# A change to a kernel

A Trainium2 kernel in Tile. Each change is traced through the code before it is run; then its result is given, and at the end why.

## The inputs

From the reference program:

~~~python
D_MODEL = 1024
BATCH = 1
SEQ = 1024
DEPTH = 1
HEAD_DIM = 64
DIFF_HEADS = 4
DIFF_WIDTH = DIFF_HEADS * 2 * HEAD_DIM
NSA_HEADS = 8
NSA_KV_HEADS = 2
NSA_GROUP = NSA_HEADS // NSA_KV_HEADS
NSA_WIDTH = NSA_HEADS * HEAD_DIM
NSA_KV_WIDTH = NSA_KV_HEADS * HEAD_DIM
CMP_BLOCK = 32
CMP_STRIDE = 16
CMP_HIDDEN = 128
SEL_BLOCK = 64
SEL_TOPN = 16
WINDOW = 512
N_GATES = 3 * NSA_HEADS
Q_BLOCK = 128
SEL_Q_BLOCK = 32
MIX_WIDTH = DIFF_WIDTH + NSA_WIDTH
D_FF = -(-8 * D_MODEL // (3 * 256)) * 256
N_ALIBI = DIFF_HEADS + NSA_HEADS
LN_EPS = 1e-5
RMS_EPS = 1e-5
NEG_INF = -1e30
DEEPNORM_ALPHA = (2.0 * DEPTH) ** 0.25
DEEPNORM_BETA = (8.0 * DEPTH) ** -0.25
OFF_DQ = 0
OFF_DK = OFF_DQ + DIFF_WIDTH
OFF_DV = OFF_DK + DIFF_WIDTH
OFF_NQ = OFF_DV + DIFF_WIDTH
OFF_CK = OFF_NQ + NSA_WIDTH
OFF_CV = OFF_CK + NSA_KV_WIDTH
OFF_SK = OFF_CV + NSA_KV_WIDTH
OFF_SV = OFF_SK + NSA_KV_WIDTH
OFF_WK = OFF_SV + NSA_KV_WIDTH
OFF_WV = OFF_WK + NSA_KV_WIDTH
N_IN = OFF_G + N_GATES
~~~

The reference program's inputs, by name, type and shape:

~~~text
x: float32 [1, 1024, 1024]
w_in: float32 [1, 1024, 2840]
diff_lq1: float32 [1, 64]
diff_lk1: float32 [1, 64]
diff_lq2: float32 [1, 64]
diff_lk2: float32 [1, 64]
diff_subln_g: float32 [1, 128]
cmp_pe_k: float32 [1, 32, 64]
cmp_w1_k: float32 [1, 2048, 128]
cmp_w2_k: float32 [1, 128, 64]
cmp_pe_v: float32 [1, 32, 64]
cmp_w1_v: float32 [1, 2048, 128]
cmp_w2_v: float32 [1, 128, 64]
w_out: float32 [1, 1024, 1024]
ln1_g: float32 [1, 1024]
ln1_b: float32 [1, 1024]
w_gate: float32 [1, 1024, 2816]
w_up: float32 [1, 1024, 2816]
w_down: float32 [1, 2816, 1024]
ln2_g: float32 [1, 1024]
ln2_b: float32 [1, 1024]
~~~

## The kernel

This version passes the check below. Parts that the changes do not touch are left out, as marked.

~~~python
import math
from contextlib import ExitStack
import numpy as np
import concourse.bass as bass
import concourse.tile as tile
from concourse import mybir
from concourse.masks import make_identity
from concourse._compat import with_exitstack
F32 = mybir.dt.float32
F32R = mybir.dt.float32r
AF = mybir.ActivationFunctionType
ALU = mybir.AluOpType
AX = mybir.AxisListType
P = 128
T = 1024
DM = 1024
NB = T // P
KT = DM // P
DFF = 2816
NF = DFF // P
NCMP = 63
NC = NCMP + 1
WIN_BLOCKS = 5
FILL_LATER = 2000
BIG = 1.0e30
ALPHA = float(np.float32(2.0 ** 0.25))
LAM_INIT = 0.8 - 0.6 * math.exp(-0.3 * 0)
SLOPES = [float(v) for v in (2.0 ** (-8.0 * (np.arange(12) + 1) / 12)).astype(np.float32)]
EPS = 1e-5
@with_exitstack
def layer_kernel(ctx: ExitStack, tc: tile.TileContext, xT, x, w_t, w_vg, w_dv, lam_in, subln,
                 pe, w1, w2, w_out, ln1, w_gate, w_up, w_down, ln2, out):
    nc = tc.nc
    const = ctx.enter_context(tc.tile_pool(name="const", bufs=1))
    big = ctx.enter_context(tc.tile_pool(name="big", bufs=8))
    slots = ctx.enter_context(tc.tile_pool(name="slots", bufs=1))
    psum = ctx.enter_context(tc.tile_pool(name="psum", bufs=1, space=bass.MemoryType.PSUM))
    dram = ctx.enter_context(tc.tile_pool(name="dram", bufs=1, space=bass.MemoryType.DRAM))
    def ps_s():
        return psum.tile([P, 512], F32, tag="S", name="psS", bufs=2)
    def ps_t():
        return psum.tile([P, 512], F32, tag="T", name="psT", bufs=3)
    def ps_o():
        return psum.tile([P, 512], F32, tag="O", name="psO", bufs=1)
    def ps_m():
        return psum.tile([P, 512], F32, tag="M", name="psM", bufs=2)
    def slot(n, dt=F32R, wide=False):
        w = 1024 + NC if n in (0, 6) else 1024
        t = slots.tile([P, w], dt, tag=f"slot{n}", name=f"slot{n}", bufs=1)
        return t if wide or w == 1024 else t[:, :1024]
    def w_tile(dt=F32R):
        return slots.tile([P, 1024], dt, tag="w", name="w", bufs=5)
    mix_d = dram.tile([NB, P, KT, P], F32, name="mix_d")
    wo_d = dram.tile([2, 4, P, 1024], F32, name="wo_d")
    x1_d = dram.tile([NB, P, DM], F32, name="x1_d")
    a_d = dram.tile([NF // 2, 7, P, 512], F32, name="a_d")
    t_d = dram.tile([NF // 2, 7, P, 512], F32, name="t_d")
    def split(src, hi, lo, l_eng="dve"):
        nc.scalar.copy(hi, src)
        eng = nc.vector if l_eng == "dve" else nc.gpsimd
        eng.tensor_sub(lo, src, hi.bitcast(F32))
    def load_split(src, hi, lo, n=1024, l_eng="dve", land=None, pieces=1):
        raw = land or w_tile(F32)
        for k in range(pieces):
            cs = slice(k * n // pieces, (k + 1) * n // pieces)
            nc.sync.dma_start(raw[:, cs], src[:, cs])
            split(raw[:, cs], hi[:, cs], lo[:, cs], l_eng)
        return hi, lo
    def load_split_here(src, hi, lo, l_eng="dve", order=(0,)):
        n = 1024 // len(order)
        for k in order:
            raw = lo[:, k * n:(k + 1) * n].bitcast(F32)
            nc.sync.dma_start(raw, src[:, k * n:(k + 1) * n])
            split(raw, hi[:, k * n:(k + 1) * n], lo[:, k * n:(k + 1) * n], l_eng)
        return hi, lo
    def w_tiles():
        lo = w_tile()
        return w_tile(), lo
    def big_tile(dt=F32R):
        return big.tile([P, 2, 1024], dt, tag="big", name="big")
    def big_tiles():
        t = big_tile()
        return [t[:, 0, :], t[:, 1, :]]
    def mm3(acc, ah, al, bh, bl, first, last, more=False):
        nc.tensor.matmul(acc, lhsT=ah, rhs=bh, start=first, stop=False, skip_group_check=more)
        nc.tensor.matmul(acc, lhsT=ah, rhs=bl, start=False, stop=False, skip_group_check=more)
        nc.tensor.matmul(acc, lhsT=al, rhs=bh, start=False, stop=last, skip_group_check=more)
    ident = const.tile([P, P], F32, name="ident")
    make_identity(nc, ident)
    mhalf = const.tile([P, 8], F32, name="mhalf")
    nc.gpsimd.memset(mhalf, -0.5)
    def rsqrt(dst, src, eng=nc.gpsimd):
        n = src.shape[-1]
        eng.tensor_scalar(dst, src, EPS, None, op0=ALU.add)
        nc.gpsimd.tensor_tensor(dst, dst, mhalf[:, :n], op=ALU.pow)
    xs = {}
    def load_x(hf, kp, pieces=1):
        xs[hf, kp] = load_split(xT[hf, kp], *big_tiles(), land=slot((0, 1, 6, 7)[kp], F32), pieces=pieces)
    def x_at(k, t0, n):
        hf, c = divmod(t0, 512)
        c += (k % 2) * 512
        return [v[:, c:c + n] for v in xs[hf, k // 2]]
    with ExitStack() as ctx_a:
        pa = ctx_a.enter_context(tc.tile_pool(name="pa", bufs=1))
        def small(shape, tag, bufs, dt=F32):
            return pa.tile(shape, dt, tag=tag, name=tag, bufs=bufs)
        def proj_rows(parts, n, i, ps, mm3=mm3):
            for wh, wl, k0, nk in parts:
                for kk in range(nk):
                    k = k0 + kk
                    mm3(ps[:, :n], *x_at(k, i * P, P), wh[:, kk * n:(kk + 1) * n], wl[:, kk * n:(kk + 1) * n],
                        k == 0, k == KT - 1)
                    yield 0.33
        def move(dst, src):
            nc.sync.dma_start(dst.bitcast(F32), src.bitcast(F32))
        def evac_k(out):
            def f(hf, ps):
                cs = slice(hf * 512, (hf + 1) * 512)
                for g in range(2):
                    own = slice(g * 64, g * 64 + 64)
                    other = slice(64 - g * 64, 128 - g * 64)
                    nc.scalar.copy(out[g][own, cs], ps[own])
                    nc.vector.tensor_sub(out[g][other, cs], ps[own], out[g][own, cs].bitcast(F32))
            return f
        def evac_q(q, scale, ps):
            nc.scalar.activation(q[0][:, 0:512], ps, AF.Copy, scale=scale)
            nc.vector.scalar_tensor_tensor(q[0][:, 512:1024], ps, scale, q[0][:, 0:512].bitcast(F32),
                                           op0=ALU.mult, op1=ALU.subtract)
            move(q[1][0:64, :], q[0][64:128, :])
            move(q[1][64:128, :], q[0][64:128, :])
            move(q[0][64:128, :], q[0][0:64, :])
        w2s = const.tile([P, 2, 64], F32, name="w2s")
        pes = const.tile([P, 2, 16], F32, name="pes")
        vcc = [const.tile([P, P], F32R, name=f"vcc{g}") for g in range(2)]
# ... lines 135 to 180 left out
        def evac_c(A):
            def f(hf, ps):
                for g in range(2):
                    src = ps[g * 64:g * 64 + 64]
                    c0 = hf * 512
                    nc.scalar.copy(A[g][0:64, c0:c0 + 512], src)
                    if hf == 0:
                        nc.vector.tensor_copy(A[g][64:128, 0:511], src[:, 1:512])
                    else:
                        nc.vector.tensor_copy(A[g][64:128, 511:1023], src)
            return f
        dsel = pa.tile([P, 1024], F32, tag="dsel", name="dsel", bufs=1)
        dwin = pa.tile([P, 640], F32, tag="dwin", name="dwin", bufs=1)
        dcmp = pa.tile([P, NC + 56], F32, tag="dcmp", name="dcmp", bufs=1)
        qscale = pa.tile([P, 12], F32, tag="qscale", name="qscale", bufs=1)
        valid = pa.tile([P, 8], F32, tag="valid", name="valid", bufs=1)
        lam = pa.tile([P, 4], F32, tag="lam", name="lam", bufs=1)
        g08 = pa.tile([P, 1], F32, tag="g08", name="g08", bufs=1)
        gates = pa.tile([P, 8, 24], F32, tag="gates", name="gates", bufs=1)
# ... lines 200 to 231 left out
        def q_of(qt, i, a):
            q = qt[1 + i // 4][a]
            c = (i % 4) * P
            return q[:, c:c + P], q[:, 512 + c:512 + c + P]
        def streamed(cols, n=1):
            return n * max(0.105, cols / 2400 + 0.0125)
        def row_ops(cols, n):
            return n * 0.24 + 0.00104 * cols
        marks, passed = [], [None]
        def proj_mm3(*args):
            n = passed[0]
            if n is None or len(marks) <= n:
                mm3(*args)
            else:
                with tc.issue_after(marks[-1 - n]):
                    mm3(*args)
        def scores(q, k, k0, width, dist, slope, m, t, cmp=None):
# ... lines 249 to 253 left out
            for h in range(n):
# ... lines 255 to 264 left out
                m1 = m if h == n - 1 else pa.tile([P, 1], F32, tag="m0", name="m0", bufs=4)
# ... lines 266 to 270 left out
        def t_tiles(width):
            if width <= 512:
                t = pa.tile([P, 1024], F32, tag="t", name="t", bufs=6)
                return [t[:, 0:512], t[:, 512:1024]]
            return [pa.tile([P, 1024], F32, tag="t", name="t", bufs=6) for _ in range(2)]
        def exps(t, width, m, r):
            nc.scalar.activation(t[:, :width], t[:, :width], AF.Exp, bias=m, scale=-1.0, accum_out=r)
        def pt_tile(dt=F32R):
            return pa.tile([P, 1024], dt, tag="pt", name="pt", bufs=3)
        def transposed_whole(srcs):
            tp = ps_t()
            for n, s in enumerate(srcs):
                nc.tensor.transpose(tp[:, n * P:(n + 1) * P], s, ident)
            w = len(srcs) * P
            pt = pt_tile(F32)
            nc.scalar.copy(pt[:, :w], tp[:, :w])
            return pt
        def transposed(srcs, rows=P):
            tp = ps_t()
            for n, s in enumerate(srcs):
                nc.tensor.transpose(tp[:rows, n * P:(n + 1) * P], s, ident)
            w = len(srcs) * P
            pt = pt_tile().rearrange("p (h n) -> p h n", h=2)
            if rows == P:
                split(tp[:, :w], pt[:, 0, :w], pt[:, 1, :w])
            else:
                nc.scalar.copy(pt[0:rows, 0, :w], tp[0:rows, :w])
                nc.vector.tensor_sub(pt[rows:2 * rows, 0, :w], tp[0:rows, :w], pt[0:rows, 0, :w].bitcast(F32))
            return pt
        def nsa_units(p, qt, K, V):
# ... lines 301 to 304 left out
            def make(i, kind):
# ... lines 306 to 309 left out
                def front():
# ... lines 311 to 314 left out
                    if kind == 0:
                        pc = pa.tile([P, 2, NC], F32, tag="pc", name="pc", bufs=3)
# ... lines 317 to 427 left out
        def proj_steps(w, hf, done):
            ps = ps_m()
            for k in range(KT):
                ks = slice(k * P, (k + 1) * P)
                proj_mm3(ps, w[0][:, ks], w[1][:, ks], *x_at(k, hf * 512, 512), k == 0, k == KT - 1)
                yield 0.65
            done(hf, ps)
        def k_fill(n, where, out, halves=(0, 1)):
            def steps():
                if 0 in halves:
                    out.extend([slot(m) for m in where])
                    out.append(load_split(w_t[n], *w_tiles(), l_eng="pool", pieces=2))
                for hf in halves:
                    yield from proj_steps(out[2], hf, evac_k(out))
                    there.add((n, hf))
            return steps, 5.2 * len(halves)
        def q_tile():
            return pa.tile([P, 1024], F32R, tag="q", name="q", bufs=4)
        def q_fill(n, hf, qt, tiles=w_tiles):
            def steps():
                if hf == 0:
                    qt.append(load_split(w_t[n], *tiles(), l_eng="pool", pieces=2))
                w = qt[0]
                def done(_, ps):
                    q = [q_tile() for _ in range(2)]
                    evac_q(q, qscale[:, n - 4:n - 3], ps)
                    qt.append(q)
                yield from proj_steps(w, hf, done)
                there.add((n, hf))
            return steps, 5.2
        dv_parts = {}
        def dv_fill(pair, where, out, blocks, tiles):
            def steps():
                if pair not in dv_parts:
                    dv_parts[pair] = [(*load_split(w_dv[pair, :, kk, :], *tiles(kk), l_eng="pool", pieces=2), 4 * kk, 4)
                                      for kk in range(2)]
                parts = dv_parts[pair]
                for i in blocks:
                    if i % 4 == 0:
                        out.append(slot(where[i // 4], F32))
                    ps = ps_m()
                    yield from proj_rows(parts, 256, i, ps, proj_mm3)
                    nc.scalar.copy(out[i // 4][:, (i % 4) * 256:(i % 4 + 1) * 256], ps[:, :256])
                    there.add(("v", pair, i))
            return steps, 2.61 * len(blocks)
        acc, wo, lnp = [None] * NB, {}, []
        def wo_copy(nh):
            def steps():
                for kp in range(KT // 2):
                    nc.sync.dma_start(wo_d[nh, kp], w_out[nh, kp])
                    yield 0.0
            return steps, 0.0
        def wo_fill(nh):
            def steps():
                for kp in range(KT // 2):
                    wo[nh, kp] = load_split_here(wo_d[nh, kp], *big_tiles(), l_eng="pool", order=(0, 1))
                yield 0.0
            return steps, 0.0
        mix_rows = {}
        def out_start(i):
            acc[i] = slot((8, 9, 10, 11, 4, 2, 3, 5)[i], F32)
            nc.sync.dma_start(acc[i], x[i * P:(i + 1) * P, :])
            mix_rows[i] = load_split_here(mix_d[i].rearrange("p k t -> p (k t)"), *w_tiles(),
                                           "dve" if i < 4 else "pool", order=(1, 0))
        def out_half(i, nh, ps):
            m = mix_rows[i]
            cs = slice(nh * 512, (nh + 1) * 512)
            for k in (4, 5, 6, 7, 0, 1, 2, 3):
                ks = slice(k * P, (k + 1) * P)
                ws = slice((k % 2) * 512, (k % 2 + 1) * 512)
                w = wo[nh, k // 2]
                mm3(ps, m[0][:, ks], m[1][:, ks], w[0][:, ws], w[1][:, ws], k == 4, k == 3)
                yield 0.65
            nc.vector.scalar_tensor_tensor(acc[i][:, cs], acc[i][:, cs], ALPHA, ps, op0=ALU.mult, op1=ALU.add)
        def norm1(i, **kw):
            layer_norm(acc[i], **kw)
            nc.sync.dma_start(x1_d[i], acc[i])
        def out_fill(i, normed):
            def steps():
                out_start(i)
                for nh in range(2):
                    yield from out_half(i, nh, ps_m())
                if normed:
                    norm1(i)
            return steps, 10.4
        def norm_params(src, after=None):
            lnp[:] = [slot(0, F32), slot(1, F32)]
            if after is not None:
                not_before(after, *lnp)
            for n in range(2):
                nc.sync.dma_start(lnp[n], src[n].unsqueeze(0).to_broadcast([P, DM]))
        def layer_norm(y, store=None, vector_only=False, st=None):
            if st is None:
                st = norm_stats(y, None, 1)
                norm_stats(y, st, 0)
            mv = const.tile([P, 4], F32, tag="mv", name="mv", bufs=2)
            nc.vector.bn_aggr(mv[:, 0:2], st)
            rsqrt(mv[:, 2:3], mv[:, 1:2], nc.vector if vector_only else nc.gpsimd)
            if vector_only:
                for hf in range(2):
                    cs = slice(hf * 512, (hf + 1) * 512)
                    nc.vector.scalar_tensor_tensor(y[:, cs], y[:, cs], mv[:, 0:1], lnp[0][:, cs],
                                                   op0=ALU.subtract, op1=ALU.mult)
                    nc.vector.scalar_tensor_tensor(y[:, cs], y[:, cs], mv[:, 2:3], lnp[1][:, cs],
                                                   op0=ALU.mult, op1=ALU.add)
                    if store is not None:
                        nc.sync.dma_start(store[:, cs], y[:, cs])
                return
            nc.vector.tensor_scalar(mv[:, 3:4], mv[:, 0:1], mv[:, 2:3], -1.0, op0=ALU.mult, op1=ALU.mult)
            nc.scalar.activation(y, y, AF.Identity, bias=mv[:, 3:4], scale=mv[:, 2:3])
            nc.gpsimd.tensor_mul(y, y, lnp[0])
            nc.vector.tensor_add(y, y, lnp[1])
            if store is not None:
                nc.sync.dma_start(store, y)
        def norm_stats(y, st, hf):
            if st is None:
                st = const.tile([P, 2, 6], F32, tag="st", name="st", bufs=4)
            nc.vector.bn_stats(st[:, hf, :], y[:, hf * 512:(hf + 1) * 512])
            return st
        def ln_fill(rows):
            def steps():
                norm_params(ln1)
                for i in rows:
                    norm1(i)
                yield 0.0
            return steps, 0.0
        def t_tile(dt=F32R):
            return pa.tile([P, 1024], dt, tag="t", name="t", bufs=6)
        warm = ps_o()
        for _ in range(8):
            nc.tensor.matmul(warm[:, :P], lhsT=ident, rhs=ident, start=True, stop=True)
        xs[0, 0], raw_x = big_tiles(), slot(0, F32)
        w3 = [w_tiles(), w_tiles(), (t_tile(), t_tile())]
        raw_w = [w_tile(F32), slot(8, F32), slot(9, F32)]
        def piece(src, raw, t, k, l_eng="dve"):
            cs = slice(k * 512, (k + 1) * 512)
            nc.sync.dma_start(raw[:, cs], src[:, cs])
            split(raw[:, cs], t[0][:, cs], t[1][:, cs], l_eng)
        piece(xT[0, 0], raw_x, xs[0, 0], 0)
        for n in range(3):
            piece(w_t[n], raw_w[n], w3[n], 0)
        piece(xT[0, 0], raw_x, xs[0, 0], 1)
        load_x(0, 1, 2)
        for n in range(3):
            piece(w_t[n], raw_w[n], w3[n], 1, "pool" if n else "dve")
        for hf in range(2):
            for kp in range(KT // 2):
                if hf or kp > 1:
                    load_x(hf, kp)
        nc.sync.dma_start(w2s, w2)
        nc.sync.dma_start(pes, pe)
        masks()
        A = [[t_tile(F32) for _ in range(2)] for _ in range(2)]
        KC, K = [slot(0, wide=True)], []
        K.append([KC[0][:, NC:], slot(1)])
        evacs = (evac_c(A[0]), evac_c(A[1]), evac_k(K[0]))
        for hf in range(2):
            ps3 = [f() for f in (ps_s, ps_m, ps_t)]
            for k in range(KT):
                ks = slice(k * P, (k + 1) * P)
                for n in range(3):
                    mm3(ps3[n], w3[n][0][:, ks], w3[n][1][:, ks], *x_at(k, hf * 512, 512), k == 0, k == KT - 1)
            for n in range(3):
                evacs[n](hf, ps3[n])
        qn = [[] for _ in range(4)]
        qd = [[] for _ in range(4)]
        kd = [[] for _ in range(4)]
        vd = [[], []]
        first_q = q_fill(4, 0, qn[0], lambda: [q_tile(), q_tile()])[0]()
        next(first_q)
        vg_parts = []
        for k0, nk in ((0, 3), (3, 3), (6, 2)):
            n = nk * 280
            hi, lo = w_tiles() if k0 == 6 else [slot(8 + 2 * (k0 // 3) + a) for a in range(2)]
            load_split(w_vg[:, k0 * 280:k0 * 280 + n], hi, lo, n)
            vg_parts.append((hi, lo, k0, nk))
        for _ in first_q:
            pass
        gelu = [compress(c, A[c]) for c in range(2)]
        KC.append(slot(6, wide=True))
        K.append([KC[1][:, NC:], slot(7)])
        V = [[slot(n) for n in sl] for sl in ((2, 3), (4, 5))]
        def vg_row(i, ps, mm3=mm3):
            yield from proj_rows(vg_parts, 280, i, ps, mm3)
            for n in range(4):
                kind, g = divmod(n, 2)
                dst = V[kind][g][:, i * P:(i + 1) * P]
                split(ps[:, n * 64:(n + 1) * 64], dst[:, 0:64], dst[:, 64:128])
            row = gates[:, i, :]
            nc.scalar.activation(row, ps[:, 256:280], AF.Exp, scale=-1.0)
            nc.vector.tensor_scalar(row, row, 1.0, None, op0=ALU.add)
            nc.vector.reciprocal(row, row)
            if i == 0:
                nc.vector.tensor_scalar(row[:, 0:24:3], row[:, 0:24:3], valid[:, 0:1], None, op0=ALU.mult)
            there.add(("vg", i))
        def vg_fill(i):
            return lambda: vg_row(i, ps_m(), proj_mm3), 3.1
        for i in range(3):
            for _ in vg_row(i, ps_t()):
                pass
        for c in range(2):
            compress_out(c, gelu[c])
        made = {}
        def nsa(p, blocks):
            if ("nsa", p) not in made:
                made["nsa", p] = nsa_units(p, qn[p], [KC[p // 2], K[p // 2][1]], [V[0][p // 2], V[1][p // 2]])
            return [(*u, {(4 + p, i // 4)} | {(3, hf) for hf in range(i // 4 + 1) if p > 1}
                     | {("vg", j) for j in range(i + 1)})
                    for i in blocks for u in made["nsa", p][2 * i:2 * i + 2]]
        def diff(h, blocks):
            if h not in made:
                made[h] = diff_units(h, qd[h], kd[h], vd[h // 2])
            return [(*made[h][i], {(8 + 2 * h, i // 4)} | {(9 + 2 * h, hf) for hf in range(i // 4 + 1)}
                     | {("v", h // 2, j) for j in range(i + 1)}) for i in blocks]
        def qf(p, hf):
            return q_fill(4 + p, hf, qn[p])
        def kf(hf):
            return k_fill(3, (), K[1], (hf,))
        def qdf(h, hf, tiles=w_tiles):
            return q_fill(8 + 2 * h, hf, qd[h], tiles)
        def kdf(h, hf):
            return k_fill(9 + 2 * h, ((0, 1), (2, 4))[h % 2], kd[h], (hf,))
        def dvf(pair, blocks):
            tiles = [lambda kk: w_tiles(), lambda kk: [slot(n) for n in ((10, 11), (3, 5))[kk]]][pair]
            return dv_fill(pair, ((8, 9), (6, 7))[pair], vd[pair], blocks, tiles)
        held = []
        def finish_held():
            while held:
                held.pop(0)()
        def held_fill():
            def steps():
                tc.cur_priority -= FILL_LATER
                held.extend(late)
                late.clear()
                finish_held()
                tc.cur_priority += FILL_LATER
                yield 0.0
            return steps, 0.0, {("row", h, 0) for h in range(4)}
        phases = [
            ([(nsa, 0, (2, 1, 0, 3, 4, 5, 6, 7))],
             [vg_fill(3), vg_fill(4), qf(0, 1), vg_fill(5), vg_fill(6), vg_fill(7), qf(1, 0), kf(0), kf(1)],
             2, 1, 80, 8),
            ([(nsa, 1, range(8))],
             [qf(1, 1), wo_copy(0), dvf(0, range(8)), qf(2, 0)], 2, 1, 80, 8),
            ([(nsa, 2, range(7))],
             [qf(2, 1), kdf(0, 0), wo_copy(1), qf(3, 0), kdf(0, 1)], 2, 1, 60, 8),
            ([(nsa, 2, (7,)), (nsa, 3, (1, 0, 2, 3, 5, 4, 6, 7))],
             [qf(3, 1), qdf(0, 0), kdf(1, 0), kdf(1, 1)], 2, 1, 60, 8),
            ([(diff, 0, (2, 1, 0, 3, 5, 4, 6, 7))],
             [qdf(0, 1), qdf(1, 0), dvf(1, range(4))], 1, 1.25, 200, None),
            ([(diff, 1, range(8))],
             [qdf(1, 1), kdf(2, 0), qdf(2, 0), kdf(2, 1)], 1, 1.4, 60, None),
            ([(diff, 2, range(4))],
             [kdf(3, 0), kdf(3, 1), qdf(3, 0)], 2, 1.25, 130, None),
            ([(diff, 3, range(4))],
             [qdf(2, 1), dvf(1, range(4, 8))], 2, 1.25, 60, None),
            ([(diff, 2, (4, 7, 6, 5))],
             [wo_fill(0), qdf(3, 1), wo_fill(1), held_fill(), out_fill(0, False), out_fill(1, False)], 2, 1.25, 40, None),
            ([(diff, 3, range(4, 8))],
             [ln_fill((0, 1)), out_fill(2, True), out_fill(3, True)], 2, 0.9, 60, None),
        ]
        pending = []
        def finish_unit(pump, later):
            held.extend(late)
            late.clear()
            if pending:
                back, work = pending.pop(0)
                tc.cur_priority += later
                back(lambda part: pump and pump(part, work))
                tc.cur_priority -= later
            finish_held()
        for parts, fillers, look, ahead, later, passed[0] in phases:
            units = [u for make, head, blocks in parts for u in make(head, blocks)]
            beside = [p[1] for p in pending] + [u[2] for u in units][:-look]
            given = sum(f[1] for f in fillers)
            even = (given + sum(pe for pe, _ in beside)) / sum(dve for _, dve in beside)
            share = lambda w: max(0.2, even * w[1] - w[0])
            rate = given / sum(map(share, beside)) * ahead
            queue = [(f[0], f[2] if len(f) > 2 else set()) for f in fillers]
            run = {"gen": None, "spent": 0.0, "due": 0.0}
            def step():
                if run["gen"] is None:
                    if not queue or not queue[0][1] <= there:
                        return False
                    run["gen"] = queue.pop(0)[0]()
                tc.cur_priority += FILL_LATER
                c = next(run["gen"], None)
                tc.cur_priority -= FILL_LATER
                if c is None:
                    run["gen"] = None
                else:
                    run["spent"] += c
                return True
            def pump(part, work):
                while run["spent"] < run["due"] + part * share(work) * rate and step():
                    pass
                if part > 0.999:
                    run["due"] += share(work) * rate
            for front, back, work, needs in units:
                while not needs <= there:
                    assert step()
                    while run["gen"]:
                        step()
                front()
                pending.append((back, work))
                while len(pending) > look:
                    finish_unit(pump, later)
            while step():
                pass
        while pending or late:
            finish_unit(None, 60)
    pb = ctx.enter_context(tc.tile_pool(name="pb", bufs=1, reuse_waits="tile"))
    LO, HI = slice(0, 512), slice(512, 1024)
    def x_tile(name):
        return [pb.tile([P, 4, 512], F32R, tag=name, name=name)]
    def x_big():
        return [big_tile().rearrange("p a (b n) -> p (a b) n", n=512)]
    def x_slots(n):
        return [w_tile().rearrange("p (k n) -> p k n", n=512) for _ in range(n)]
    X = {n: (x_tile(f"x{n}h"), x_tile(f"x{n}l")) for n in ("11", "21")}
    def x_put(name, i, rows):
        tp = ps_t()
        for k in range(4):
            nc.tensor.transpose(tp[:, k * P:(k + 1) * P], rows[:, k * P:(k + 1) * P], ident)
        src = tp.rearrange("p (k t) -> p k t", t=P)
        h, l = X[name]
        n = 4 // len(h)
        cs = slice((i % 4) * P, (i % 4 + 1) * P)
        for j in range(len(h)):
            split(src[:, j * n:(j + 1) * n], h[j][:, :, cs], l[j][:, :, cs])
    def half_tile(n):
        return pb.tile([P, 512], F32, tag=f"half{n}", name=f"half{n}")
    def x_sums(i):
        b11, b21 = acc[i - 4][:, LO], acc[i - 4][:, HI]
        b12, b22 = acc[i][:, LO], acc[i][:, HI]
        t3, t2 = half_tile(2 * (i % 2)), half_tile(2 * (i % 2) + 1)
        nc.vector.tensor_sub(b11, b12, b11)
        nc.vector.tensor_sub(t3, b22, b12)
        x_put("T3", i, t3)
        nc.vector.tensor_sub(t2, b22, b11)
        x_put("T2", i, t2)
        nc.gpsimd.tensor_sub(b21, b21, t2)
    def out_half_now(i, nh, ps):
        for _ in out_half(i, nh, ps):
            pass
    for i in (4, 5):
        out_start(i)
    for i in range(4):
        x_put("11", i, acc[i][:, LO])
        x_put("21", i, acc[i][:, HI])
        if i == 2:
            for nh in range(2):
                out_half_now(4, nh, ps_s())
            norm1(4)
    for n in ("T3", "T2"):
        X[n] = (x_tile(f"x{n}h"), x_tile(f"x{n}l"))
    for nh in range(2):
        out_half_now(5, nh, ps_m())
    x_sums(4)
    norm1(5)
    for i in (6, 7):
        out_start(i)
    for nh in range(2):
        out_half_now(6, nh, ps_s())
    x_sums(5)
    norm1(6)
    for nh in range(2):
        out_half_now(7, nh, ps_m())
    x_sums(6)
    norm1(7, vector_only=True)
    turns = {"banks": 0, "gate": 0}
    def banks():
        turns["banks"] += 1
        return [ps_s(), ps_s(), ps_m(), ps_m()] if turns["banks"] % 2 else [ps_o(), ps_t(), ps_t(), ps_t()]
    def product(bank, op, name, more=False):
        for k in range(4):
            n = 4 // len(X[name][0])
            bh, bl = (t[k // n][:, k % n, :] for t in X[name])
            ks = slice(k * P, (k + 1) * P)
            mm3(bank, op[0][:, ks], op[1][:, ks], bh, bl, not more and k == 0, k == 3, more)
    def one_op(n, src):
        t = slot(n)
        split(src, t[:, LO], t[:, HI])
        return t[:, LO], t[:, HI]
    def two_ops(raw):
        t = big_tiles()
        split(raw, *t)
        return [[v[:, part] for v in t] for part in (LO, HI)]
    def gate_up(u, w, f, sa):
        raw1, raw2 = slot((6, 7)[u % 2], F32), slot(0, F32) if u % 2 else w_tile(F32)
        nc.sync.dma_start(raw1, w[f])
        nc.sync.dma_start(raw2, w[f + 1])
        a11, a12, a21, a22 = raw1[:, LO], raw1[:, HI], raw2[:, LO], raw2[:, HI]
        c11, c12, c21, u_ = banks()
        places = (5, 10, 9) if u == 1 else (4, 2, 3)
        o11, o12 = two_ops(raw1)
        product(c11, o11, "11")
        nc.scalar.copy(sa, c11)
        product(c11, o12, "21", True)
        yield c11
        sb, sc = half_tile(2), half_tile(3)
        nc.vector.tensor_sub(a21, a11, a21)
        o3 = one_op(places[0], a21)
        yield
        nc.vector.tensor_sub(a21, a22, a21)
        nc.vector.tensor_add(a11, a21, a11)
        nc.vector.tensor_sub(a12, a12, a21)
        o1, o4 = two_ops(raw1)
        o2 = one_op(places[1], a21)
        o22 = one_op(places[2], a22)
        product(c21, o3, "T3")
        nc.scalar.copy(sb, c21)
        product(c12, o1, "T1")
        nc.scalar.copy(sc, c12)
        nc.gpsimd.tensor_add(sb, sb, sc)
        product(c12, o4, "22", True)
        product(u_, o2, "T2")
        nc.vector.tensor_add(sa, u_, sa)
        nc.gpsimd.tensor_add(sb, sb, sa)
        nc.vector.tensor_add(sc, c12, sa)
        product(c21, o22, "T4", True)
        nc.vector.tensor_add(sa, c21, sa)
        yield (c11, sc), (sa, sb)
    def gate_tile():
        turns["gate"] += 1
        return slot((1, 8, 5)[(turns["gate"] - 1) % 3], F32)
    def down_weights(p):
        f1, f2 = slot(11, F32), slot(9, F32)
        nc.sync.dma_start(f1, w_down[2 * p])
        nc.sync.dma_start(f2, w_down[2 * p + 1])
        for n, t in ((0, f1[:, LO]), (1, f2[:, LO]), (2, f2[:, HI])):
            nc.sync.dma_start(t_d[p, n], t)
        nc.vector.tensor_sub(f1[:, HI], f2[:, HI], f1[:, HI])
        nc.vector.tensor_add(f1[:, LO], f1[:, HI], f1[:, LO])
        nc.vector.tensor_sub(f2[:, HI], f2[:, HI], f1[:, LO])
        nc.vector.tensor_sub(f2[:, LO], f2[:, LO], f1[:, LO])
        for n, t in ((1, f2[:, HI]), (2, f1[:, LO]), (3, f1[:, HI]), (4, f2[:, LO])):
            nc.sync.dma_start(t_d[p, 2 + n], t)
    def hidden_operands(p, g):
        a11, a21, a12, a22 = g[0][:, LO], g[0][:, HI], g[1][:, LO], g[1][:, HI]
        q0, q1 = slot(10, F32), slot(11, F32)
        nc.sync.dma_start(a_d[p, 0], a11)
        nc.sync.dma_start(a_d[p, 1], a12)
        nc.sync.dma_start(a_d[p, 2], a22)
        nc.vector.tensor_sub(a21, a11, a21)
        nc.vector.tensor_sub(q0[:, LO], a22, a21)
        nc.vector.tensor_add(q0[:, HI], q0[:, LO], a11)
        nc.vector.tensor_sub(q1[:, LO], a12, q0[:, LO])
        for n, t in ((3, a21), (2, q0[:, LO]), (1, q0[:, HI]), (4, q1[:, LO])):
            nc.sync.dma_start(a_d[p, 2 + n], t)
# ... lines 878 to 912 left out
    A_AT = {1: 0, 2: 1, 4: 2, 5: 3, 6: 4, 7: 5, 3: 6}
    B_AT = {1: 0, 2: 1, 3: 2, 5: 3, 6: 4, 7: 5, 4: 6}
    n_step = [0]
    X_TAGS = ["x11h", "x11l", "x21h", "x21l", "xT3h", "xT3l", "xT2h", "xT2l"]
    PLACES = X_TAGS[:6] + ["big"] * 4 + X_TAGS[6:] + ["big"] * 4
    def place():
        n_step[0] += 1
        return PLACES[(n_step[0] - 1) % len(PLACES)]
    def down_operand(n, p, where):
        op = big_tile() if where == "big" else pb.tile([P, 2, 1024], F32R, tag=where, name="op")
        raw = op[:, 1, :].bitcast(F32)
        nc.sync.dma_start(raw[:, LO], a_d[p, A_AT[n]])
        nc.sync.dma_start(raw[:, HI], t_d[p, B_AT[n]])
        split(raw, op[:, 0, :], op[:, 1, :])
        return op
    def mm_down(bank, op, j, first, last, more):
        js = slice(j * P, (j + 1) * P)
        mm3(bank, op[:, 0, js], op[:, 1, js], op[:, 0, HI], op[:, 1, HI], first, last, more)
    NP = NF // 2
    def down(n, bs, more=False):
        for p in range(NP):
            op = down_operand(n, p, place())
            for j in range(4):
                mm_down(bs[j], op, j, not more and p == 0, p == NP - 1, more)
    def halves(*n):
        return [t[:, part] for t in [slot(k, F32) for k in n] for part in (LO, HI)]
    def not_before(src, *tiles):
        for t in tiles:
            nc.vector.tensor_copy(t[:, 0:1], src[:, 0:1])
    def residual(i, t, after):
        acc[i] = t
        not_before(after, t)
        nc.sync.dma_start(t, x1_d[i])
    def add_to(i, part, src):
        dst = acc[i][:, part]
        nc.vector.scalar_tensor_tensor(dst, dst, ALPHA, src, op0=ALU.mult, op1=ALU.add)
# ... lines 949 to 980 left out
    for j in range(4):
# ... lines 982 to 985 left out
        s = const.tile([P, 3, 6], F32, tag="st3", name="st3", bufs=4)[:, :3 if j == 3 else 2, :]
# ... lines 987 to 1001 left out
def _cols(w, start, n):
    return w[:, start:start + n].reshape(KT, P, n).transpose(1, 0, 2)
def _layout(inputs):
# ... lines 1005 to 1007 left out
    OFF_DQ, OFF_DK, OFF_DV, OFF_NQ = 0, 512, 1024, 1536
    OFF_CK, OFF_CV, OFF_SK, OFF_SV, OFF_WK, OFF_WV, OFF_G = 2048, 2176, 2304, 2432, 2560, 2688, 2816
# ... lines 1010 to 1022 left out
    tiles = lambda m: m.reshape(KT, P, NF, P).transpose(2, 1, 0, 3).reshape(NF, P, KT * P)
# ... lines 1024 to 1041 left out
def kernel(**inputs):
# ... lines 1043 to 1046 left out
    for name, a in _layout(inputs).items():
        a = np.ascontiguousarray(a)
        arrays[f"in_{name}_dram"] = a
        args.append(nc.dram_tensor(f"in_{name}_dram", a.shape, mybir.dt.from_np(a.dtype), kind="ExternalInput").ap())
    args.append(nc.dram_tensor("out_0_dram", (T, DM), F32, kind="ExternalOutput").ap())
# ... lines 1052 to 1056 left out
~~~

## The check

Each version is built for the chip and then run in the instruction-level simulator with its race detector on. The run must end, and the outputs must be finite and agree with the reference within bounds. A version can fail by a data race, a semaphore race, a deadlock, NaN or inf, wrong values, a read of memory that it has not written, or a refusal by the build. The simulator fills memory that was never written with NaN and refuses most reads of bytes that still belong to an earlier tile. Tile gives a tile its slot at its first write; tiles of one tag take their slots in the order in which the code first writes them, while other ready work may be reordered; a deadlock over slots is found when the kernel is built.

## Change 1, to the kernel above

~~~diff
--- before.py
+++ after.py
@@ -665,16 +665,15 @@
             return steps, 0.0, {("row", h, 0) for h in range(4)}
         phases = [
             ([(nsa, 0, (2, 1, 0, 3, 4, 5, 6, 7))],
-             [vg_fill(3), vg_fill(4), qf(0, 1), vg_fill(5), vg_fill(6), vg_fill(7), qf(1, 0), kf(0), kf(1)],
-             2, 1, 80, 8),
+             [vg_fill(3), vg_fill(4), qf(0, 1), vg_fill(5), vg_fill(6), vg_fill(7), qf(1, 0)], 2, 1, 80, 8),
             ([(nsa, 1, range(8))],
-             [qf(1, 1), wo_copy(0), dvf(0, range(8)), qf(2, 0)], 2, 1, 80, 8),
+             [qf(1, 1), kf(0), kf(1), qf(2, 0)], 2, 1, 80, 8),
             ([(nsa, 2, range(7))],
-             [qf(2, 1), kdf(0, 0), wo_copy(1), qf(3, 0), kdf(0, 1)], 2, 1, 60, 8),
+             [qf(2, 1), wo_copy(0), dvf(0, range(8)), qf(3, 0)], 2, 1, 60, 8),
             ([(nsa, 2, (7,)), (nsa, 3, (1, 0, 2, 3, 5, 4, 6, 7))],
-             [qf(3, 1), qdf(0, 0), kdf(1, 0), kdf(1, 1)], 2, 1, 60, 8),
+             [qf(3, 1), wo_copy(1), kdf(0, 0), kdf(0, 1), qdf(0, 0), kdf(1, 0)], 2, 1, 60, 8),
             ([(diff, 0, (2, 1, 0, 3, 5, 4, 6, 7))],
-             [qdf(0, 1), qdf(1, 0), dvf(1, range(4))], 1, 1.25, 200, None),
+             [kdf(1, 1), qdf(0, 1), qdf(1, 0), dvf(1, range(4))], 1, 1.25, 200, None),
             ([(diff, 1, range(8))],
              [qdf(1, 1), kdf(2, 0), qdf(2, 0), kdf(2, 1)], 1, 1.4, 60, None),
             ([(diff, 2, range(4))],
~~~

### Trace

1. The diff, in order.
 - Phase 0 (nsa 0): `kf(0), kf(1)` leave. They touch tag `w`, one `M` bank each, and `K[1]` (slots 6 and 7).
 - Phase 1 (nsa 1): now `qf(1,1), kf(0), kf(1), qf(2,0)`. `wo_copy(0)` and `dvf(0, range(8))` leave (`wo_d`, slots 8 and 9).
 - Phase 2 (nsa 2, blocks 0-6): now `qf(2,1), wo_copy(0), dvf(0), qf(3,0)`. `kdf(0,*)` (slots 0 and 1) and `wo_copy(1)` leave.
 - Phase 3: now `qf(3,1), wo_copy(1), kdf(0,0), kdf(0,1), qdf(0,0), kdf(1,0)`.
 - Phase 4 (diff 0): `kdf(1,1)` (slots 2 and 4, second halves) is put first.
 - No tile shape, tag or `bufs` changes.

2. Does every unit find its needs, or does `assert step()` fire on an empty queue? Nsa 1 needs `(5,0)`, `(5,1)` and all `vg`: phase 0 drains `qf(1,0)` and vg 3-7 through `while step(): pass`, and phase 1 starts with `qf(1,1)`. Nsa 2 needs `(3,0)` and from block 4 `(3,1)`: both are added in phase 1. It needs `(6,0)` from phase 1, and `(6,1)` from the head of phase 2. Nsa 3 needs `(7,0)` from phase 2 and `(7,1)` from the head of phase 3. Diff 0 needs `(9,0)`, `(9,1)`, `(8,0)` (phase 3) and `("v",0,j)` (phase 2). Block 5 needs `(8,1)`, which `qdf(0,1)`, second in the queue, supplies. Diff 1 needs `(11,1)`, added in phase 4, and `(10,0)`, phase 4. All are met.

3. Does `K[1]` hold data before nsa 2 reads it? `evac_k(out)` writes `out[0]` and `out[1]`, the views `KC[1][:, NC:]` and slot 7. `kf(0)` appends the weights as `out[2]`, and `kf(1)` uses them. Only `p > 1` selects `KC[p // 2]` with index 1, and those fronts start in phase 2. Closed by the set `(3, hf)`.

4. Slots of the moved outputs.
 - `dvf(0)` takes slots 8 and 9 as `vd[0]`. Their earlier tiles are the pair of `vg_parts[0]`, last read by `vg_fill(7)` in phase 0.
 - `kdf(0,0)` takes slots 0 and 1 in phase 3. The old tiles are `KC[0]` and `K[0][1]`, read by nsa 0 and 1, whose last pending units are finished at the start of phase 2.
 - `kdf(1,0)` takes slots 2 and 4, group 0 of V, with the same last readers. Nsa 3 uses slots 3 and 5, untouched until `dvf(1)` as before.
 - `kdf(2,0)` still retakes slots 0 and 1 in phase 5, after diff 0.

5. Can tag `w` (5 buffers) lock? A load takes lo, hi and a raw tile. At `kf(0)`, `qf(1,1)` has finished with its pair, so 3 are in use. `qf(2,0)` loads after `kf(1)`: 3. `dvf(0)` loads after `qf(2,1)`: pair, then pair plus raw, 2+3 = 5, fits. `qf(3,0)` follows all eight blocks. `kdf(0,0)` follows `qf(3,1)`: 3. `qdf(0,0)` follows `kdf(0,1)`: 3. `kdf(1,0)` loads while the pair of `qd[0]` waits for `qdf(0,1)`: 2+3 = 5. Across the phase edge no `w` load comes before `kdf(1,1)` and `qdf(0,1)`; `qdf(1,0)` then finds both pairs free.

6. Tag `q` (4 buffers, two per half). The order of q fills stays (0,0), (0,1), (1,0), (1,1), (2,0), (2,1), (3,0), (3,1), then diff. The risk is an evacuation that holds an `M` bank while it waits for readers traced later. Phase 2 now has `given` = 5.2+20.88+5.2 = 31.28, so `qf(2,1)` ends at about 17% of the share, possibly among the backs of nsa 1 block 7. Its tiles wait for `q(1,1)`, whose fronts are traced by then. A remaining reader in a back would itself need no later `q` tile; the bank use of `back` is left out. In phase 3, `qf(3,1)` ends at 5.2/26 = 20%, by which time both fronts of nsa 2 block 7 are traced. `qdf(0,0)` now starts at 15.6/26 = 60% instead of 25%, a later claim on the tiles of `q(3,0)`. No cycle appears.

7. Issue edges. `proj_mm3` reads `passed[0]` when it traces, so `kdf(1,1)` in phase 4 uses plain `mm3`; the others point at a mark already traced. `start` on k=0 and `stop` on k=7 stay inside one `M` tile (one per fill, in `dvf` one per block), so no group is split over the phase edge: the `while step()` drain ends each generator.

8. `wo_copy`: both copies write `wo_d` by phase 3, and `wo_fill` reads them in phase 8 through tracked DRAM tiles. `cost 0` adds nothing to `given`, and no division by zero arises. The x tiles in `big` stay live until `dvf(1, range(4, 8))`, before `wo_fill(0)` claims them.

9. Weighing: every consumer still follows its producer and every reused slot has its readers traced earlier. The riskiest new access is the pair of `w` tiles of `kd[1]` carried from phase 3 to phase 4 beside those of `qd[0]`; it is closed by `kdf(1,1), qdf(0,1)` heading the queue before any load. Hidden uses of `M` or `w` in the omitted units leave a small deadlock risk. The forecast is that the version passes.

Verdict before the run: it passes the check (chance of passing: 89 in 100).

### Result

The version passed the check. It also gave the right result on a Trainium2 chip.

## Why change 1 passed

A near version deadlocked:

~~~text
DeadlockException: Deadlock detected!
Tile big_6941 (needed by I-6942, InstDMACopy from kernel.py::73) is waiting for a slot of tag 'big' (without tag= or offset=, a tile's tag is its name) of pool 'big' (bufs=8); all of that tag's slots are held by big_105, big_131, big_148, big_153, big_158, big_163, big_168, big_173.
Tile w_2447 (needed by I-2450, InstTensorCopy from kernel.py::59) is waiting for a slot of tag 'w' (without tag= or offset=, a tile's tag is its name) of pool 'slots' (bufs=5); all of that tag's slots are held by w_1980, w_1981, w_2184, w_2185, w_2448.
If the tiles on a line above must be live at the same time, raise bufs= for their tag or give some of them another tag.
[cut]
~~~

From that version to this one:

~~~diff
--- before.py
+++ after.py
@@ -668,9 +668,9 @@
              [vg_fill(3), vg_fill(4), qf(0, 1), vg_fill(5), vg_fill(6), vg_fill(7), qf(1, 0)], 2, 1, 80, 8),
             ([(nsa, 1, range(8))],
-             [qf(1, 1), kf(0), qf(2, 0), wo_copy(0), dvf(0, range(4))], 2, 1, 80, 8),
+             [qf(1, 1), kf(0), kf(1), qf(2, 0)], 2, 1, 80, 8),
             ([(nsa, 2, range(7))],
-             [dvf(0, range(4, 8)), kf(1), qf(2, 1), wo_copy(1), kdf(0, 0), qf(3, 0)], 2, 1, 60, 8),
+             [qf(2, 1), wo_copy(0), dvf(0, range(8)), qf(3, 0)], 2, 1, 60, 8),
             ([(nsa, 2, (7,)), (nsa, 3, (1, 0, 2, 3, 5, 4, 6, 7))],
-             [kdf(0, 1), qf(3, 1), qdf(0, 0), kdf(1, 0)], 2, 1, 60, 8),
+             [qf(3, 1), wo_copy(1), kdf(0, 0), kdf(0, 1), qdf(0, 0), kdf(1, 0)], 2, 1, 60, 8),
             ([(diff, 0, (2, 1, 0, 3, 5, 4, 6, 7))],
              [kdf(1, 1), qdf(0, 1), qdf(1, 0), dvf(1, range(4))], 1, 1.25, 200, None),
~~~

The tight place is tag `w`, with `bufs=5`. `dvf(0, range(8))` needs all five alone: the first `w_tiles()` pair stays in `dv_parts`, then a second pair and a raw `w_tile(F32)` are claimed, 2 + 3. No other fill's pair may be open then. The passing order ensures this. `kf(1)` ends in phase 1, `qf(2, 1)` precedes `dvf` in phase 2 and ends `qf(2, 0)`'s pair, and `qf(3, 0)` loads only after all eight blocks.

The near version put `dvf(0, range(4))` after `kf(0)` and `qf(2, 0)`, with `kf(1)` and `qf(2, 1)` still queued behind `dvf(0, range(4, 8))`. The message fits: likely `w_1980`/`w_1981` are `kf(0)`'s pair, `w_2184`/`w_2185` `qf(2, 0)`'s, and `w_2448` the raw tile of the first `dvf` load. The copy I-2450 then finds no slot for `w_2447`. The fills that would free the pairs take `ps_m()` banks after the `dvf` blocks, and a tag's tiles are first written in code order, so the wait closes. The `big_6941` line is likely a consequence: the eight x tiles keep readers behind the jam.

The deciding rule, slots per tag and first writes in order, comes from the code and the stated check; the message confirms it.

The trace in hindsight. Step 5 decided it: it counted `dvf(0)` as "pair, then pair plus raw, 2+3 = 5, fits", after `qf(2,1)`.

Step 8 is false in "The x tiles in `big` stay live until `dvf(1, range(4, 8))`, before `wo_fill(0)` claims them". `qdf(3, 1)` stands after `wo_fill(0)` in phase 8 and still reads the four second-half x tiles. `wo_fill(0)` needs four tiles, and the four first-half ones have their last reader in `qdf(3, 0)`, phase 6. The conclusion survives.

Steps 6 and 9 left open hidden uses of `M` or `w` in the omitted units; the successful build settles them for deadlock in this order.

To carry over. When fills that keep a weight pair between two halves are reordered, count the open pairs of the shared tag at each load, including the raw tile and any fill that opens two pairs itself, and where the count would exceed `bufs` check that the closing halves come earlier in the queue.
